# Deferring the next-to-last MoE pass's scatter into the last pass of a hand-synchronised hybrid block kernel, with reassigned PSUM banks and SBUF scratch

A Trainium2 kernel in raw Bass, reviewed for correctness before it was run.

## The reference

~~~python
import math
import jax, jax.numpy as jnp
from jax import lax
import numpy as np
D_MODEL = 1024
BATCH = 1
SEQ = 256
DEPTH = 1
POOL_WIDTH = D_MODEL // 2
POOL_WINDOWS = (2, 4, 8, 16)
N_POOL_GROUPS = 4
POOL_GROUP = POOL_WIDTH // N_POOL_GROUPS
HEAD_DIM = 64
N_Q_HEADS = (D_MODEL // 2) // HEAD_DIM
N_KV_HEADS = N_Q_HEADS // 4
Q_PER_KV = N_Q_HEADS // N_KV_HEADS
ATTN_WIDTH = N_Q_HEADS * HEAD_DIM
KV_WIDTH = N_KV_HEADS * HEAD_DIM
WINDOW = 128
BLOCK = 128
N_BUCKETS = 32
MAX_DISTANCE = 128
N_EXPERTS = 32
TOP_K = 4
D_FF = D_MODEL
SWIGLU_LIMIT = 7.0
SWIGLU_ALPHA = 1.702
RMS_EPS = 1e-5
IN_WIDTH = POOL_WIDTH + ATTN_WIDTH + 2 * KV_WIDTH + 2 * D_MODEL
SPLITS = (POOL_WIDTH,
          POOL_WIDTH + ATTN_WIDTH,
          POOL_WIDTH + ATTN_WIDTH + KV_WIDTH,
          POOL_WIDTH + ATTN_WIDTH + 2 * KV_WIDTH,
          POOL_WIDTH + ATTN_WIDTH + 2 * KV_WIDTH + D_MODEL)
kernel_name = "hybrid_pool_swa_sink_moe"
def rmsnorm(x, g):
    xf = x.astype(jnp.float32)
    y = xf * lax.rsqrt(jnp.mean(xf * xf, axis=-1, keepdims=True) + RMS_EPS)
    return (y * g.astype(jnp.float32)).astype(x.dtype)
def t5_bucket(dist):
    max_exact = N_BUCKETS // 2
    d = np.maximum(dist, 1).astype(np.float32)
    large = max_exact + (np.log(d / max_exact) / math.log(MAX_DISTANCE / max_exact)
                         * (N_BUCKETS - max_exact)).astype(np.int32)
    large = np.minimum(large, N_BUCKETS - 1)
    return np.where(dist < max_exact, dist, large).astype(np.int32)
def multiscale_pool(u, pool_w, pool_scale):
    B, S, _ = u.shape
    ug = u.reshape(B, S, N_POOL_GROUPS, POOL_GROUP).astype(jnp.float32)
    cs = jnp.cumsum(ug, axis=1)
    cs0 = jnp.pad(cs, ((0, 0), (1, 0), (0, 0), (0, 0)))
    pos = jnp.arange(1, S + 1, dtype=jnp.float32)
    means = []
    for g, w in enumerate(POOL_WINDOWS):
        lo = jnp.pad(cs0[:, :S + 1 - w, g], ((0, 0), (w - 1, 0), (0, 0)))
        cnt = jnp.minimum(pos, float(w))[None, :, None]
        means.append((cs[:, :, g] - lo) / cnt)
    z = (jnp.stack(means, axis=2) - ug).astype(u.dtype)
    z = jnp.einsum('bsgc,gcd->bsgd', z, pool_w)
    return z.reshape(B, S, POOL_WIDTH) * pool_scale
def sliding_window_attention(q, k, v, sinks, rel_bias):
    B, S, _ = q.shape
    nb = S // BLOCK
    qb = q.reshape(B, nb, BLOCK, N_KV_HEADS, Q_PER_KV, HEAD_DIM)
    k4 = k.reshape(B, S, N_KV_HEADS, HEAD_DIM)
    v4 = v.reshape(B, S, N_KV_HEADS, HEAD_DIM)
    pad = ((0, 0), (BLOCK, 0), (0, 0), (0, 0))
    kp, vp = jnp.pad(k4, pad), jnp.pad(v4, pad)
    blk = (B, nb, BLOCK, N_KV_HEADS, HEAD_DIM)
    kb = jnp.concatenate([kp[:, :S].reshape(blk), k4.reshape(blk)], axis=2)
    vb = jnp.concatenate([vp[:, :S].reshape(blk), v4.reshape(blk)], axis=2)
    qi = np.arange(BLOCK)[:, None]
    kj = np.arange(2 * BLOCK)[None, :]
    dist = BLOCK + qi - kj
    in_band = (dist >= 0) & (dist < WINDOW)
    bucket = t5_bucket(np.clip(dist, 0, None))
    bias = jnp.transpose(rel_bias[bucket].astype(jnp.float32), (2, 0, 1))
    bias = bias.reshape(N_KV_HEADS, Q_PER_KV, BLOCK, 2 * BLOCK)
    kpos = (np.arange(nb)[:, None, None] - 1) * BLOCK + kj[None]
    mask = in_band[None] & (kpos >= 0)
    scores = jnp.einsum('bnqhgd,bnkhd->bnhgqk', qb, kb,
                        preferred_element_type=jnp.float32) * (HEAD_DIM ** -0.5)
    scores = jnp.where(mask[None, :, None, None], scores + bias[None, None], -1e30)
    sink = jnp.broadcast_to(sinks.astype(jnp.float32).reshape(1, 1, N_KV_HEADS, Q_PER_KV, 1, 1),
                            scores.shape[:-1] + (1,))
    probs = jax.nn.softmax(jnp.concatenate([scores, sink], axis=-1), axis=-1)[..., :-1]
    out = jnp.einsum('bnhgqk,bnkhd->bnqhgd', probs.astype(v.dtype), vb)
    return out.reshape(B, S, ATTN_WIDTH)
def clamped_swiglu(hu):
    glu, lin = hu[..., ::2], hu[..., 1::2]
    glu = jnp.minimum(glu, SWIGLU_LIMIT)
    lin = jnp.clip(lin, -SWIGLU_LIMIT, SWIGLU_LIMIT)
    return glu * jax.nn.sigmoid(SWIGLU_ALPHA * glu) * (lin + 1.0)
def moe(h, w_router, b_router, w_up, b_up, w_down, b_down):
    B, S, D = h.shape
    t = h.reshape(-1, D)
    logits = (t @ w_router + b_router).astype(jnp.float32)
    top_vals, top_idx = lax.top_k(logits, TOP_K)
    top_w = jax.nn.softmax(top_vals, axis=-1)
    gates = jnp.einsum('tk,tke->te', top_w, jax.nn.one_hot(top_idx, N_EXPERTS, dtype=jnp.float32))
    out = jnp.zeros((t.shape[0], D), jnp.float32)
    for e in range(N_EXPERTS):
        act = clamped_swiglu(t @ w_up[e] + b_up[e])
        out = out + gates[:, e:e + 1] * (act @ w_down[e] + b_down[e]).astype(jnp.float32)
    return out.astype(h.dtype).reshape(B, S, D)
def setup_inputs(seed: int = 0) -> dict:
    key = jax.random.key(seed)
    ks = jax.random.split(key, 20)
    f32 = jnp.float32
    n = lambda k, shape, s: jax.random.normal(k, shape, f32) * s
    return {
        "x": n(ks[0], (BATCH, SEQ, D_MODEL), 1.0),
        "norm1_g": 1.0 + n(ks[1], (DEPTH, D_MODEL), 0.02),
        "w_in": n(ks[2], (DEPTH, D_MODEL, IN_WIDTH), D_MODEL ** -0.5),
        "pool_w": n(ks[3], (DEPTH, N_POOL_GROUPS, POOL_GROUP, POOL_GROUP), POOL_GROUP ** -0.5),
        "pool_scale": 1.0 + n(ks[4], (DEPTH, POOL_WIDTH), 0.02),
        "w_pool_proj": n(ks[5], (DEPTH, POOL_WIDTH, D_MODEL), POOL_WIDTH ** -0.5),
        "sinks": n(ks[6], (DEPTH, N_Q_HEADS), 1.0),
        "w_attn_proj": n(ks[7], (DEPTH, ATTN_WIDTH, D_MODEL), ATTN_WIDTH ** -0.5),
        "w_out": n(ks[8], (DEPTH, D_MODEL, D_MODEL), D_MODEL ** -0.5),
        "norm2_g": 1.0 + n(ks[9], (DEPTH, D_MODEL), 0.02),
        "w_router": n(ks[10], (DEPTH, D_MODEL, N_EXPERTS), D_MODEL ** -0.5),
        "b_router": n(ks[11], (DEPTH, N_EXPERTS), 0.01),
        "w_up": n(ks[12], (DEPTH, N_EXPERTS, D_MODEL, 2 * D_FF), D_MODEL ** -0.5),
        "b_up": n(ks[13], (DEPTH, N_EXPERTS, 2 * D_FF), 0.01),
        "w_down": n(ks[14], (DEPTH, N_EXPERTS, D_FF, D_MODEL), D_FF ** -0.5),
        "b_down": n(ks[15], (DEPTH, N_EXPERTS, D_MODEL), 0.01),
        "rel_bias": n(ks[16], (N_BUCKETS, N_Q_HEADS), 0.5),
        "final_g": 1.0 + n(ks[17], (D_MODEL,), 0.02),
    }
def reference(x, norm1_g, w_in, pool_w, pool_scale, w_pool_proj, sinks, w_attn_proj, w_out,
              norm2_g, w_router, b_router, w_up, b_up, w_down, b_down, rel_bias, final_g):
    for l in range(DEPTH):
        h = rmsnorm(x, norm1_g[l])
        u, q, k, v, g_pool, g_attn = jnp.split(h @ w_in[l], SPLITS, axis=-1)
        y_pool = multiscale_pool(u, pool_w[l], pool_scale[l]) @ w_pool_proj[l]
        y_attn = sliding_window_attention(q, k, v, sinks[l], rel_bias) @ w_attn_proj[l]
        mixed = jax.nn.sigmoid(g_pool) * y_pool + jax.nn.sigmoid(g_attn) * y_attn
        x = x + mixed @ w_out[l]
        x = x + moe(rmsnorm(x, norm2_g[l]), w_router[l], b_router[l], w_up[l], b_up[l],
                    w_down[l], b_down[l])
    return rmsnorm(x, final_g)
_drawn_inputs = setup_inputs
def setup_inputs(seed=0):
    import zlib
    import numpy as np
    out = dict(_drawn_inputs(seed))
    spreads = {}
    factors = {'sinks': 2.829, 'b_up': 8.0, 'b_down': 8.0, 'final_g': 2.871}
    for name, (base, spread) in spreads.items():
        noise = np.random.default_rng([zlib.crc32(name.encode()), seed]).standard_normal(out[name].shape)
        drawn = base * np.exp(spread * noise) if base else spread * noise
        out[name] = __import__('jax').numpy.asarray(drawn.astype(out[name].dtype))
    for name, factor in factors.items():
        out[name] = (out[name] * factor).astype(out[name].dtype)
    return out
~~~

## The kernel before

This version passed the check below.

Parts that the change does not touch are left out, as marked.

~~~python
import math
from contextlib import ExitStack
import numpy as np
import concourse.bass as bass
from concourse import mybir
F32 = mybir.dt.float32
I32 = mybir.dt.int32
ALU = mybir.AluOpType
ACT = mybir.ActivationFunctionType
AX = mybir.AxisListType
P = 128
D = 1024
SEQ = 256
TT = SEQ // P
KD = D // P
POOL_WIDTH = 512
POOL_WINDOWS = (2, 4, 8, 16)
NG = len(POOL_WINDOWS)
PAD = max(POOL_WINDOWS)
HEADS, KV_HEADS, HD = 8, 2, 64
ATTN_WIDTH = HEADS * HD
KW = ATTN_WIDTH // P
WINDOW = 128
N_BUCKETS, MAX_DISTANCE = 32, 128
MASKED = -1e30
E, TOP_K = 32, 4
LIMIT, ALPHA, EPS = 7.0, 1.702, 1e-5
SLOTS = P // 2
PASSES = E // 2
ROUNDS = SEQ // SLOTS - 1
LISTED = 16
NJ, CH = 4, 512
CF = CH // 2
UNRANKED = 1024.0
R = 10
SLOT = KD * CH
LANDED = 16
BIAS_PASS = 2
C_U, C_KV, C_Q, C_GP, W_POOL, C_GPA, W_ATTN, C_GA, C_GA2, W_OUT0, W_OUT1 = range(11)
MIXER_LOADS = 11
W_IN_LOAD = [C_U, C_Q, C_KV, C_GP, C_GPA, C_GA, C_GA2]
GATE_POOL_AT = POOL_WIDTH + ATTN_WIDTH + 2 * KV_HEADS * HD
GATE_ATTN_AT = GATE_POOL_AT + D
KK, MH = 4, 2
UP_LOADS = 2 * KK
LOADS = UP_LOADS + 2 * MH
EXPERTS_AT = MIXER_LOADS + 1
ALL_LOADS = EXPERTS_AT + PASSES * LOADS
FIRST, LAST = 0, PASSES - 1
IN_PARTS = ([(FIRST, LOADS - 2), (FIRST, LOADS - 1), (FIRST + 1, 0), (FIRST + 1, 1), (FIRST + 1, 2), (FIRST + 1, 3)]
# ... lines 51 to 75 left out
LANDED_AT, LANDED_LOADS = count_landed()
UNITS = ([(f"xT{m}", "act") for m in range(4)]
# ... lines 78 to 88 left out
UNIT = {name: n for n, (name, _) in enumerate(UNITS)}
# ... lines 90 to 103 left out
def hybrid_block_kernel(nc, x, norm1_g, w_in, pool_w, pool_scale, w_pool_proj, sinks, w_attn_proj,
# ... lines 105 to 109 left out
    skew = nc.dram_tensor("skew", [HEADS, 3 * WINDOW], F32, kind="Internal").ap()
    with ExitStack() as ctx:
        def sb(name, shape, dt=F32):
            return ctx.enter_context(nc.sbuf_tensor(name, shape, dt))
        def sem(name):
            return ctx.enter_context(nc.semaphore(name))
        ring = sb("ring", [P, R, SLOT])
        bank = [ctx.enter_context(nc.psum_tensor(f"bank{i}", [P, CH], F32)) for i in range(8)]
# ... lines 118 to 246 left out
        bias_done, bias_added = sem("bias_done"), sem("bias_added")
        y0_copied, y1_copied = sem("y0_copied"), sem("y1_copied")
        ids_ready = sem("ids_ready")
        pick_ready, spread_ready, rows_ready = sem("pick_ready"), sem("spread_ready"), sem("rows_ready")
        gather_done, xg_copied = sem("gather_done"), sem("xg_copied")
        spreadT_done, spreadT_copied = sem("spreadT_done"), sem("spreadT_copied")
        scatter_done = sem("scatter_done")
        added = sem("added")
        scaled_ready, result0_ready, result1_ready = sem("scaled_ready"), sem("result0_ready"), sem("result1_ready")
        def emptied_at(name):
# ... lines 257 to 259 left out
                return x1T_ready, int(name[4:]) + 5
            if name == "squares":
                return std_ready, 2 * TT
            n = UNIT[name]
            by = UNITS[n][1]
            return emptied[by], sum(b == by for _, b in UNITS[:n + 1])
        def load_at(n):
            return full[n % R], LANDED * (n // R + 1)
        up_banks, down_banks, turn_bank, gather_bank = bank[0:4], bank[4:6], bank[6], bank[7]
        def scatter_bank(q, last):
            return bank[(6, 7, 4, 5)[q] if last else (6, 4, 5, 7)[q]]
        def gate_bufs(j, last):
            at = y if j % 2 and last else swi
            return [at[:, n * CF:(n + 1) * CF] for n in range(3)]
        def slot_of(load):
            return (EXPERTS_AT + load) % R
        block = ctx.enter_context(nc.Block())
        @block.sync
        def _(sp):
            def load_w_in(n, c):
                wide = min(CH, w_in_d.shape[1] - c * CH)
                sp.dma_start(ring[:, n % R, 0:KD * wide].rearrange("p (k n) -> p k n", k=KD),
                             w_in_d[:, c * CH:c * CH + wide].rearrange("(k p) n -> p k n", p=P)).then_inc(full[n % R], LANDED)
            def load_rows(n, src):
                sp.dma_start(ring[:, n % R, :].rearrange("p (k n) -> p k n", n=D),
                             src.rearrange("(k p) n -> p k n", p=P)).then_inc(full[n % R], LANDED)
            def load_expert(slot, load, pair):
# ... lines 287 to 303 left out
            def load_half(slot, g, load, h, landed):
# ... lines 305 to 309 left out
                else:
                    m = (load - UP_LOADS) // 2
                    src = w_down_d[2 * g + e:2 * g + e + 1, m * CH:(m + 1) * CH, :].rearrange("e (p k) n -> p (e k n)", p=P)
                sp.dma_start(ring[:, slot, part], src[:, part]).then_inc(landed, 16)
            def load_tail(n):
                src = w_down_d[2 * LAST:2 * LAST + 2, CH:2 * CH, n * CH:(n + 1) * CH].rearrange("e (p k) n -> p e k n", p=P)
# ... lines 316 to 340 left out
            def wait_freed(g, load):
# ... lines 342 to 347 left out
                elif kk == KK - 1:
                    sp.wait_ge(cols_done, NJ * (g + 1))
                else:
                    sp.wait_ge(up_done, (KK - 1) * g + kk + 1)
# ... lines 352 to 413 left out
        def _(pool):
# ... lines 415 to 435 left out
            for step in range(NG):
# ... lines 437 to 441 left out
                nc.gpsimd.tensor_tensor(dst[:, step:NG, PAD:], src[:, step:NG, PAD:],
                                        src[:, step:NG, PAD - far:PAD + SEQ - far], ALU.add).then_inc(summed, 1)
                src = dst
            for t in range(TT):
# ... lines 446 to 449 left out
            for j in range(NJ):
                glu, lin, sig = gate_bufs(j, True)
                pool.wait_ge(gated_ready, LAST * NJ + (j + 1))
                pool.wait_ge(sigmoid_ready, LAST * NJ + (j + 1))
                nc.gpsimd.tensor_tensor(hid[:, j * CF:(j + 1) * CF], lin, sig, ALU.mult).then_inc(hid_ready, 1)
            pool.wait_ge(extra_ready, 1)
            extras = pool.value_load(n_extra[0:1, 0:1], min_val=0, max_val=LISTED)
            pool.wait_ge(fin_loaded, 16)
            for t in range(TT):
                pool.wait_ge(added, (extras + PASSES) * 4 + (t - 3))
                nc.gpsimd.tensor_tensor(result[:, t, 0:CH], acc[:, t, 0:CH], fin_g[:, 0:CH], ALU.mult).then_inc(scaled_ready, 1)
        @block.scalar
        def _(act):
# ... lines 463 to 477 left out
            for m in range(4):
                act.wait_ge(unit_done, UNIT[f"xT{m}"] + 1)
                nc.scalar.copy(xT[:, 2 * m:2 * m + 2, :].rearrange("p k t -> p (k t)"), bank[UNIT[f"xT{m}"] % 8][:, :]).then_inc(emptied["act"], 1)
            act.dma_start(pwt, pool_w[0].rearrange("g c d -> c g d")).then_inc(pw_loaded, 16)
            act.dma_start(snk, sinks[0].partition_broadcast(P)).then_inc(sinks_loaded, 16)
            act.dma_start(w_rt, w_router[0].rearrange("(k p) e -> p k e", p=P)).then_inc(router_loaded, 16)
            act.dma_start(b_rt[:, :], b_router[0].partition_broadcast(P)).then_inc(router_loaded, 16)
            act.dma_start(g2, norm2_g[0].rearrange("(k p) -> p k", p=P), allow_slow_non_contiguous=True).then_inc(g2_loaded, 16)
            act.dma_start(psc, pool_scale[0].rearrange("(k p) -> p k", p=P), allow_slow_non_contiguous=True).then_inc(psc_loaded, 16)
            act.dma_start(g2x[:, :], norm2_g[0].rearrange("(p k) -> p k", p=P)).then_inc(g2x_loaded, 16)
            for i in range(2):
# ... lines 489 to 515 left out
            for i in range(1, 6, 2):
# ... lines 517 to 519 left out
                dst = dst.rearrange("p h k q -> p (h k q)") if i < 4 else dst.rearrange("p h q -> p (h q)")
                nc.scalar.copy(dst, bank[u % 8][:, :]).then_inc(emptied["act"], 1)
            for c in range(KD - 1, 2 * KD):
                gate_sigmoid(c)
            act.wait_ge(unit_done, UNIT[f"gate_attn{KD - 1}"] + 1)
            nc.scalar.copy(x1T[:, KD // 2:KD, :], xT[:, KD // 2:KD, :]).then_inc(xT_moved, 1)
            link(nc.scalar.activation(warm, eps, ACT.Sqrt))
            for c in range(KD):
# ... lines 528 to 536 left out
            for j in range(4):
                t, half = j % 2, j // 2
                act.wait_ge(unit_done, UNIT[f"back{j}"] + 1)
                nc.scalar.activation(x1r[:, t, :].rearrange("p (k c q) -> p k c q", k=KD, c=KD)[:, :, 4 * half:4 * half + 4, :],
                                     bank[UNIT[f"back{j}"] % 8][:, :].rearrange("p (c k q) -> p k c q", c=4, k=KD), ACT.Copy,
                                     scale=rstd[:, t:t + 1]).then_inc(emptied["act"], 1)
            link(nc.scalar.activation(warm, eps, ACT.Exp))
            for j in range(NJ):
                act.dma_start(bdn[j * E:(j + 1) * E, :], b_down[0][:, j * CF:(j + 1) * CF]).then_inc(bdn_loaded, 16)
            act.wait_ge(centred, 1)
            nc.scalar.activation(expd, dist_max, ACT.Exp).then_inc(expd_ready, 1)
            link(nc.scalar.activation(warm, eps, ACT.Sigmoid))
            def copy_spreadT(g):
                act.wait_ge(spreadT_done, g + 1)
                nc.scalar.copy(spreadT, down_banks[0][:, 0:SEQ]).then_inc(spreadT_copied, 1)
            def copy_hidT(g, m):
                act.wait_ge(hidT_done, g * MH + (m + 1))
                nc.scalar.copy(hidT[:, 4 * m:4 * m + 4, :].rearrange("p k s -> p (k s)"), turn_bank[:, :]).then_inc(hidT_copied, 1)
            def act_pass(g, biased=False, last=False):
                copy_spreadT(g)
                if biased:
                    act.wait_ge(gateT_done, 1)
                    nc.scalar.copy(gateT, down_banks[1][:, 0:SEQ]).then_inc(gateT_copied, 1)
                for j in range(NJ):
                    glu, lin, sig = gate_bufs(j, last)
                    act.wait_ge(glu_ready, g * NJ + (j + 1))
                    nc.scalar.activation(sig, glu, ACT.Sigmoid, scale=ALPHA).then_inc(sigmoid_ready, 1)
                for m in range(MH):
                    copy_hidT(g, m)
                act.wait_ge(down0_done, g + 1)
                nc.scalar.copy(y[:, 0:CH], down_banks[0][:, :]).then_inc(y0_copied, 1)
            for g in range(PASSES):
                act_pass(g, biased=(g == BIAS_PASS), last=(g == LAST))
            act.wait_ge(extra_ready, 1)
            extras = act.value_load(n_extra[0:1, 0:1], min_val=0, max_val=LISTED)
# ... lines 572 to 577 left out
            for n in range(2):
                for t in range(TT):
                    act.wait_ge(added, (extras + PASSES) * 4 + (2 * n + t - 3))
                    link(nc.scalar.activation(squares[:, t, n * CH:(n + 1) * CH], acc[:, t, n * CH:(n + 1) * CH], ACT.Square,
                                              accum_out=ss_half[:, t, n:n + 1]))
# ... lines 583 to 596 left out
        def _(pe):
            def begin(name):
# ... lines 599 to 601 left out
                return bank[n % 8]
            def keep_warm(b, n):
                for _ in range(n):
                    nc.tensor.matmul(b[:, 0:P], ident[:, :], ident[:, :], start=True, stop=True)
            pe.wait_ge(consts, 4)
            keep_warm(bank[UNIT["u1"]], 4)
            pe.wait_ge(g1_loaded, 16)
            nc.tensor.matmul(bank[UNIT["u0"]][:, 0:KD], g1_rows, ident[0:KD, 0:KD], start=True, stop=True).then_inc(g1_turned, 1)
            keep_warm(bank[UNIT["u1"]], 4)
            bs = [begin(f"xT{m}") for m in range(4)]
# ... lines 612 to 625 left out
            b = begin("bias_rows")
            nc.tensor.matmul(b[0:HEADS, 0:3 * WINDOW], rel, bmap, start=True, stop=True).then_inc(unit_done, 1)
            def chunk(n, wide=CH):
                return ring[:, n % R, 0:KD * wide].rearrange("p (k n) -> p k n", k=KD)
# ... lines 630 to 669 left out
            for blk, keys, groups in ((1, 2 * WINDOW, ((0, 1, 2, 3), (4, 5, 6, 7))), (0, WINDOW, (tuple(range(8)),))):
                for n, hs in enumerate(groups):
                    bs = [begin(f"scores{blk}_{2 * n + odd}") for odd in range(2)]
                    for at, h in enumerate(hs):
# ... lines 674 to 677 left out
                        if at >= len(hs) - 2:
                            ins.then_inc(unit_done, 1)
            def gated(kind, at, w_load, rhs, channels, rhs_ready):
                for c in channels:
                    n = W_IN_LOAD[(at + c * P) // CH]
# ... lines 683 to 772 left out
            pe.wait_ge(x1sq_ready, KD)
            squares_part(x1sq[1], False).then_inc(unit_done, 2)
            add_logits().then_inc(logits_done, 1)
            turn_back(0, [1, 2, 3]).then_inc(unit_done, 1)
# ... lines 777 to 783 left out
            nc.tensor.matmul(b[:, E:2 * E], ones, chosen[:, 0, :], start=True, stop=False)
            nc.tensor.matmul(b[:, E:2 * E], before, chosen[:, 1, :], start=False, stop=True).then_inc(unit_done, 1)
            b = begin("served")
            nc.tensor.matmul(b[:, 0:E], ones, chosen[:, 0, :], start=True, stop=False)
            nc.tensor.matmul(b[:, 0:E], ones, chosen[:, 1, :], start=False, stop=True).then_inc(unit_done, 1)
            def gather(g, lo, hi, b, done):
                pe.wait_ge(pick_ready, g + 1)
# ... lines 791 to 800 left out
            def turn_gate():
                pe.wait_ge(gate4_ready, 1)
                for t in range(TT):
                    ins = nc.tensor.transpose(down_banks[1][:, t * P:(t + 1) * P], gate4[:, t].rearrange("p j e -> p (j e)"), ident[:, :])
                ins.then_inc(gateT_done, 1)
            def down_bias(t):
                for j in range(NJ):
                    ins = nc.tensor.matmul(bank[4 + j][:, t * CF:(t + 1) * CF], gateT[j * E:(j + 1) * E, t * P:(t + 1) * P], bdn[j * E:(j + 1) * E, :],
                                           start=True, stop=True)
                ins.then_inc(bias_done, 1)
            def up_bias(g):
                pe.wait_ge(rows_ready, g + 1)
                for j in range(NJ):
                    nc.tensor.matmul(up_banks[j][:, :], row_buf[j * E:(j + 1) * E, 0:P], bup[j * E:(j + 1) * E, :], start=True,
                                     stop=False, skip_group_check=True)
            def turn_hid(g, m, pairs):
                pe.wait_ge(hid_ready, g * NJ + (NJ if pairs else 2 * (m + 1)))
                if m >= 1:
                    pe.wait_ge(hidT_copied, g * MH + m)
                for c in range(4):
                    part = hid[:, 4 * m + c::KD] if pairs else hid[:, m * CH + c:(m + 1) * CH:4]
                    ins = nc.tensor.transpose(turn_bank[:, c * P:(c + 1) * P], part, ident[:, :])
                ins.then_inc(hidT_done, 1)
            def scatter(g, q, last=False, parts=1):
                t, n = q % 2, q // 2
                for i in range(parts):
                    part = slice(i * CH // parts, (i + 1) * CH // parts)
                    if t == 0:
                        pe.wait_ge(*((y0_copied, g + 1) if n == 0 else (y1_copied, 2 * g + (2 if parts == 1 else i + 1))))
                    ins = nc.tensor.matmul(scatter_bank(q, last)[:, part], spreadT[:, t * P:(t + 1) * P],
                                           y[:, n * CH + part.start:n * CH + part.stop], start=True, stop=True)
                ins.then_inc(scatter_done, 1)
            def finish_pass_before(g):
                pe.wait_ge(xg_copied, g * 2 + 1)
                gather(g, 4, 8, gather_bank, gather_done)
                for q in range(4):
                    if q == 3:
                        pe.wait_ge(xg_copied, g * 2 + 2)
                    scatter(g - 1, q)
            def pe_pass(g, slot_load, following, split=False, first=False, second=False, pairs=False, biased=False, later=False):
                def up(k, j, w):
                    for e in range(2):
                        ins = nc.tensor.matmul(up_banks[j][e * SLOTS:(e + 1) * SLOTS, :], xgT[:, k, e * SLOTS:(e + 1) * SLOTS],
                                               w[e].rearrange("p (k n) -> p k n", k=2)[:, k % 2, j * CH:(j + 1) * CH],
                                               start=False, stop=(k == KD - 1), skip_group_check=True)
                    return ins
                for kk in range(KK):
                    if split and kk == KK - 1 or second and kk <= 1:
                        w = [ring[:, slot_of(g * LOADS + 2 * kk + e), :] for e in range(2)]
                    else:
                        w = [slot_load(2 * kk + e) for e in range(2)]
                    if first:
                        if kk == 0:
                            pe.wait_ge(begun_copied, 1)
                        if kk == 1:
                            pe.wait_ge(xg_copied, 1)
                        if kk == 2:
                            turn_spread(g)
                            pe.wait_ge(xg_copied, 2)
                    elif kk % 2 == 0:
                        pe.wait_ge(xg_copied, g * 2 + (kk // 2 + 1))
                    if not first and kk == 2:
                        pe.wait_ge(added, g * 4)
                        turn_spread(g)
                    if biased and kk == 2:
                        turn_gate()
                    if biased and kk == 3:
                        pe.wait_ge(bdn_loaded, 16 * NJ)
                        pe.wait_ge(spreadT_copied, g + 1)
                        pe.wait_ge(gateT_copied, 1)
                        for t in range(TT):
                            down_bias(t)
                    if kk < KK - 1:
                        for k in (2 * kk, 2 * kk + 1):
                            if second and kk <= 1:
                                pe.wait_ge((second_landed + third_landed)[k], 32)
                            for j in range(NJ):
                                ins = up(k, j, w)
                            if first:
                                ins.then_inc((rows_freed, up_done, rows2_freed, up_done, rows3_freed, up_done)[k], 1)
                            if first and k == 0:
                                pe.wait_ge(*emptied_at("served"))
                                gather(g, 2, 4, turn_bank, gather_done)
                            if first and k == 2:
                                gather(g, 4, 8, gather_bank, gather_done)
                        if not first:
                            ins.then_inc(up_done, 1)
                        if later and kk == 0:
                            finish_pass_before(g)
                    elif split:
                        for k in (2 * kk, 2 * kk + 1):
                            pe.wait_ge(last_up_landed[k % 2], 32)
                            for j in range(NJ):
                                ins = up(k, j, w)
                                if k == KD - 1:
                                    ins.then_inc(cols_done, 1)
                    else:
                        for j in range(NJ):
                            for k in (2 * kk, 2 * kk + 1):
                                ins = up(k, j, w)
                            ins.then_inc(cols_done, 1)
                if biased:
                    pe.wait_ge(bias_added, 2)
                if following and pairs:
                    gather(g + 1, 0, 4, gather_bank, gather_done)
                turn_hid(g, 0, pairs)
                if following and not pairs:
                    gather(g + 1, 0, 4, gather_bank, gather_done)
                if split:
                    keep_warm(gather_bank, 5)
                    turn_hid(g, 1, pairs)
                pe.wait_ge(hidT_copied, g * MH + 1)
                pe.wait_ge(spreadT_copied, g + 1)
                def down(k, n, w):
                    for e in range(2):
                        ins = nc.tensor.matmul(down_banks[n][e * SLOTS:(e + 1) * SLOTS, :], hidT[:, k, e * SLOTS:(e + 1) * SLOTS], w[e],
                                               start=(k == 0), stop=(k == KD - 1), skip_group_check=True)
                    return ins
                if split:
                    w = [ring[:, slot_of(g * LOADS + UP_LOADS + e), :].rearrange("p (k n) -> p k n", k=4) for e in range(2)]
                else:
                    w = [slot_load(UP_LOADS + e).rearrange("p (k n) -> p k n", k=4) for e in range(2)]
                for k in range(4):
                    if split and k % 2 == 0:
                        pe.wait_ge(last_down_landed[k // 2], 32)
                    if split and k == 0:
                        pe.wait_ge(hidT_copied, g * MH + 2)
                    for n in range(2):
                        ins = down(k, n, [w[e][:, k, n * CH:(n + 1) * CH] for e in range(2)])
                ins.then_inc(down_done, 1)
                if not split:
                    turn_hid(g, 1, pairs)
                pe.wait_ge(hidT_copied, g * MH + 2)
                if split:
                    last = [ring[:, slot_of(g * LOADS + LOADS - 2 + n), :].rearrange("p (e k n) -> p e k n", e=2, n=CH) for n in range(2)]
                    pe.wait_ge(tail_landed[0], 32)
                    for k in range(4, 8):
                        ins = down(k, 0, [last[0][:, e, k % 4, :] for e in range(2)])
                    ins.then_inc(down0_done, 1)
                    pe.wait_ge(tail_landed[1], 32)
                    for k in (4, 5):
                        down(k, 1, [last[1][:, e, k % 4, :] for e in range(2)])
                    for q in (0, 1):
                        scatter(g, q, last=True)
                    pe.wait_ge(tail_landed[2], 32)
                    for k in (6, 7):
                        ins = down(k, 1, [last[1][:, e, k % 4, :] for e in range(2)])
                    ins.then_inc(down_done, 1)
                    for q in (2, 3):
                        scatter(g, q, last=True, parts=2)
                else:
                    if first:
                        for h in range(2):
                            pe.wait_ge(early_landed[h], 32)
                        w = [ring[:, slot_of(LOADS - 2 + e), :].rearrange("p (k n) -> p k n", k=4) for e in range(2)]
                    else:
                        w = [slot_load(UP_LOADS + 2 + e).rearrange("p (k n) -> p k n", k=4) for e in range(2)]
                    for n in range(2):
                        for k in range(4, 8):
                            ins = down(k, n, [w[e][:, k % 4, n * CH:(n + 1) * CH] for e in range(2)])
                        ins.then_inc((down0_done, down_done)[n], 1)
                    if following:
                        up_bias(g + 1)
                    else:
                        for q in range(4):
                            scatter(g, q)
            pe.wait_ge(*emptied_at("back3"))
            keep_warm(gather_bank, 2)
            gather(0, 0, 2, gather_bank, begun)
            pe.wait_ge(bup_loaded, 16 * NJ)
            up_bias(0)
            def main_load(g):
# ... lines 973 to 985 left out
            with pe.If(extras > 0):
                with pe.Fori(0, extras) as t:
                    def slot_load(load):
# ... lines 989 to 992 left out
                        return ring[:, slot, :]
                    pe.wait_ge(added, (t + PASSES) * 4)
                    gather(t + PASSES, 0, 4, gather_bank, gather_done)
                    gather(t + PASSES, 4, 8, turn_bank, gather_done)
# ... lines 997 to 1001 left out
        def _(dve):
# ... lines 1003 to 1079 left out
            def gated(kind, c, n):
# ... lines 1081 to 1085 left out
                else:
# ... lines 1087 to 1089 left out
                    dve.wait_ge(*emptied_at(f"{kind}{c}"))
                    nc.vector.tensor_tensor(mixedT[:, c, :], mixedT[:, c, :], swi[:, 2 * CF:3 * CF], ALU.add).then_inc(mixed_ready, 1)
            for c in range(KD - 1):
                gated("gate_pool", c, c)
# ... lines 1094 to 1112 left out
            for c in range(KD):
# ... lines 1114 to 1116 left out
                else:
                    dve.wait_ge(unit_done, UNIT[f"outT{c - 4}"] + 1)
                nc.vector.tensor_tensor(x1T[:, c, :], x1T[:, c, :], b[:, (c // 4) * SEQ:(c // 4 + 1) * SEQ], ALU.add).then_inc(x1T_ready, 1)
                if 1 <= c < KD - 1:
                    dve.wait_ge(x1sq_ready, c + 1)
                    if c >= 2:
                        dve.wait_ge(x1sq_added, c - 1)
                    nc.vector.tensor_tensor(sq_sum, sq_sum, x1sq[c % 2], ALU.add).then_inc(x1sq_added, 1)
            dve.wait_ge(consts, 9)
            b = bank[UNIT["logits"] % 8]
            dve.wait_ge(parts_done, 1)
            nc.vector.tensor_copy(parts, b[:, 0:SEQ]).then_inc(parts_copied, 1)
            dve.wait_ge(std_ready, 2 * TT)
            nc.vector.reciprocal(rstd[:, 0:TT], std[:, 0:TT]).then_inc(rstd_ready, TT)
# ... lines 1131 to 1149 left out
            link(ins)
            nc.vector.tensor_tensor(chosen, above, equal, ALU.add).then_inc(chosen_ready, 1)
            nc.vector.tensor_tensor(dist_max, logits, top[:, :, 0:1].broadcast_to([P, TT, E]), ALU.subtract).then_inc(centred, 1)
            dve.wait_ge(chosen_ready, 1)
            b = unit("ranks")
            empties(nc.vector.scalar_tensor_tensor(rank[:, :, :].rearrange("p t e -> p (t e)"), chosen.rearrange("p t e -> p (t e)"),
                                                   -UNRANKED, b[:, 0:2 * E], ALU.mult, ALU.add))
            dve.wait_ge(*emptied_at("ranks"))
            pick4 = pick.rearrange("p t (e s) -> p t e s", e=2)
# ... lines 1159 to 1165 left out
                two = bass.ds(pair * 2, 2)
                dve.wait_ge(pick_ready, g + 1)
                nc.vector.tensor_tensor(spread4, pick4, gate[:, :, two].unsqueeze(3).broadcast_to([P, TT, 2, SLOTS]),
                                        ALU.mult).then_inc(spread_ready, 1)
            def build_rows(pair):
                nc.vector.tensor_copy(rows, ident_e[:, bass.ds(pair * 2, 2)].unsqueeze(2).broadcast_to([P, 2, SLOTS])).then_inc(rows_ready, 1)
            def scale_xg(lo, hi, b):
                return nc.vector.tensor_tensor(xgT[:, lo:hi, :], b[:, 0:(hi - lo) * P].rearrange("p (k s) -> p k s", k=hi - lo),
                                               g2x[:, lo:hi].unsqueeze(2).broadcast_to([P, hi - lo, P]), ALU.mult)
            def copy_xg(g, n, b):
                dve.wait_ge(gather_done, g * 2 + (n + 1))
                scale_xg(4 * n, 4 * n + 4, b).then_inc(xg_copied, 1)
            def add(q, last=False):
                t, n = q % 2, q // 2
                nc.vector.tensor_tensor(acc[:, t, n * CH:(n + 1) * CH], acc[:, t, n * CH:(n + 1) * CH],
                                        scatter_bank(q, last)[:, :], ALU.add).then_inc(added, 1)
            def add_bias(t):
                dve.wait_ge(bias_done, TT)
                for j in range(NJ):
                    ins = nc.vector.tensor_tensor(acc[:, t, j * CF:(j + 1) * CF], acc[:, t, j * CF:(j + 1) * CF],
                                                  bank[4 + j][:, t * CF:(t + 1) * CF], ALU.add)
                ins.then_inc(bias_added, 1)
            def prepare(g):
                build_pick(g + 1)
                dve.wait_ge(up_done, KK - 1 if g == FIRST else g * (KK - 1) + 1)
                build_rows(g + 1)
                dve.wait_ge(spreadT_done, g + 1)
                build_spread(g + 1, g + 1)
            def dve_pass(g, following, last=False):
                for j in range(NJ):
                    glu, lin, sig = gate_bufs(j, last)
                    sets = 2 if last else 1
                    dve.wait_ge(cols_done, g * NJ + (j + 1))
                    if j >= sets:
                        dve.wait_ge(hid_ready, g * NJ + (j + 1 - sets))
                    pairs = up_banks[j][:, :].rearrange("p (f two) -> p f two", two=2)
                    nc.vector.tensor_scalar(glu, pairs[:, :, 0], LIMIT, None, ALU.min).then_inc(glu_ready, 1)
                    nc.vector.tensor_scalar(lin, pairs[:, :, 1], -LIMIT, LIMIT, ALU.max, ALU.min).then_inc(lin_ready, 1)
                    dve.wait_ge(lin_ready, g * NJ + (j + 1))
                    nc.vector.scalar_tensor_tensor(lin, lin, 1.0, glu, ALU.add, ALU.mult).then_inc(gated_ready, 1)
                    if last:
                        continue
                    dve.wait_ge(gated_ready, g * NJ + (j + 1))
                    dve.wait_ge(sigmoid_ready, g * NJ + (j + 1))
                    nc.vector.tensor_tensor(hid[:, j * CF:(j + 1) * CF], lin, sig, ALU.mult).then_inc(hid_ready, 1)
                if following:
                    copy_xg(g + 1, 0, gather_bank)
                def copy_y1():
                    dve.wait_ge(down_done, g * MH + MH)
                    for i in range(2):
                        part = slice(i * CF, (i + 1) * CF)
                        nc.vector.tensor_copy(y[:, CH + part.start:CH + part.stop], down_banks[1][:, part]).then_inc(y1_copied, 1)
                if not last:
                    copy_y1()
                if following:
                    copy_xg(g + 1, 1, gather_bank)
                for q in range(4):
                    if last and q == 2:
                        copy_y1()
                    dve.wait_ge(scatter_done, g * 4 + (q + 1))
                    add(q, last)
            build_pick(0)
            dve.wait_ge(g2x_loaded, 16)
            empties(nc.vector.tensor_copy(served[:, :], unit("served")[:, 0:E]))
            build_rows(0)
            dve.wait_ge(begun, 1)
            scale_xg(0, 2, gather_bank).then_inc(begun_copied, 1)
            dve.wait_ge(expd_ready, 1)
            link(nc.vector.tensor_tensor(expd, expd, chosen, ALU.mult))
            link(nc.vector.tensor_reduce(gsum, expd, AX.X, ALU.add))
            link(nc.vector.reciprocal(ginv, gsum))
            nc.vector.tensor_tensor(gate[:, :, :], expd, ginv.unsqueeze(2).broadcast_to([P, TT, E]), ALU.mult).then_inc(gates_ready, 1)
            dve.wait_ge(gates_ready, 1)
            nc.vector.tensor_copy(gate4, gate[:, :, :].unsqueeze(2).broadcast_to([P, TT, NJ, E])).then_inc(gate4_ready, 1)
            dve.wait_ge(gather_done, 1)
            scale_xg(2, 4, turn_bank).then_inc(xg_copied, 1)
            build_spread(0, 0)
            copy_xg(0, 1, gather_bank)
            n_codes = ROUNDS * PASSES
            code, want, left = extra[:, 0:n_codes], extra[:, 48:48 + n_codes], extra[:, 96:96 + n_codes]
            fuller, best, live = extra[:, 144:160], extra[:, 160:176], extra[:, 176:192]
            count, code_i, round_i = extra[:, 192:193], extra[:, 208:224].bitcast(I32), extra[:, 224:240].bitcast(I32)
            nc.vector.tensor_scalar(code, ids0[:, 0:n_codes], -1.0, n_codes - UNRANKED, ALU.mult, ALU.add)
            dve.wait_ge(*emptied_at("served"))
            both = served[:, :].rearrange("p (g e) -> p g e", e=2)
# ... lines 1251 to 1277 left out
            with dve.If(extras > 0):
                with dve.Fori(0, extras) as t:
                    pair = dve.value_load(x_pair[0:1, bass.ds(t, 1)], min_val=0, max_val=PASSES - 1)
                    nc.vector.tensor_scalar(ids[:, :], ids0[:, :], x_off[:, bass.ds(t, 1)], None, ALU.add).then_inc(ids_ready, 1)
                    dve.wait_ge(ids_ready, t + 1)
                    build_pick(pair)
# ... lines 1284 to 1296 left out
_INS = ["x", "norm1_g", "w_in", "pool_w", "pool_scale", "w_pool_proj", "sinks", "w_attn_proj", "w_out", "norm2_g",
        "w_router", "b_router", "w_up", "b_up", "w_down", "b_down", "rel_bias", "final_g"]
def kernel(**inputs):
# ... lines 1300 to 1303 left out
    for name in _INS:
        a = np.ascontiguousarray(inputs[name])
        arrays[f"in_{name}"] = a
        args.append(nc.dram_tensor(f"in_{name}", a.shape, mybir.dt.from_np(a.dtype), kind="ExternalInput").ap())
    arrays["in_buckets"] = bucket_map()
    args.append(nc.dram_tensor("in_buckets", arrays["in_buckets"].shape, F32, kind="ExternalInput").ap())
    out = nc.dram_tensor("out", (1, SEQ, D), F32, kind="ExternalOutput").ap()
# ... lines 1311 to 1314 left out
~~~

## The change

The change takes the scatter matmuls of pass 14 out of the early part of pass 15, where they sat between the up-projection matmuls. They run instead while the gates of pass 15 are computed, in place of the dummy warm-up matmuls. They write the four up-projection banks as VectorE finishes reading each one. To keep pass 14's `y` and `spreadT` alive that long, the last pass puts its odd gate buffers in `m_buf` and its transposed spread matrix in `gateT`. Pass 15's own first two scatters move behind its last down-projection matmul, where its other two already stood.

~~~diff
--- before.py
+++ after.py
@@ -268,10 +268,12 @@
         up_banks, down_banks, turn_bank, gather_bank = bank[0:4], bank[4:6], bank[6], bank[7]
         def scatter_bank(q, last):
             return bank[(6, 7, 4, 5)[q] if last else (6, 4, 5, 7)[q]]
         def gate_bufs(j, last):
-            at = y if j % 2 and last else swi
+            at = m_buf if j % 2 and last else swi
             return [at[:, n * CF:(n + 1) * CF] for n in range(3)]
+        def spreadT_of(last):
+            return gateT if last else spreadT
         def slot_of(load):
             return (EXPERTS_AT + load) % R
         block = ctx.enter_context(nc.Block())
         @block.sync
@@ -545,16 +547,16 @@
                 act.dma_start(bdn[j * E:(j + 1) * E, :], b_down[0][:, j * CF:(j + 1) * CF]).then_inc(bdn_loaded, 16)
             act.wait_ge(centred, 1)
             nc.scalar.activation(expd, dist_max, ACT.Exp).then_inc(expd_ready, 1)
             link(nc.scalar.activation(warm, eps, ACT.Sigmoid))
-            def copy_spreadT(g):
+            def copy_spreadT(g, last=False):
                 act.wait_ge(spreadT_done, g + 1)
-                nc.scalar.copy(spreadT, down_banks[0][:, 0:SEQ]).then_inc(spreadT_copied, 1)
+                nc.scalar.copy(spreadT_of(last), down_banks[0][:, 0:SEQ]).then_inc(spreadT_copied, 1)
             def copy_hidT(g, m):
                 act.wait_ge(hidT_done, g * MH + (m + 1))
                 nc.scalar.copy(hidT[:, 4 * m:4 * m + 4, :].rearrange("p k s -> p (k s)"), turn_bank[:, :]).then_inc(hidT_copied, 1)
             def act_pass(g, biased=False, last=False):
-                copy_spreadT(g)
+                copy_spreadT(g, last)
                 if biased:
                     act.wait_ge(gateT_done, 1)
                     nc.scalar.copy(gateT, down_banks[1][:, 0:SEQ]).then_inc(gateT_copied, 1)
                 for j in range(NJ):
@@ -820,25 +822,29 @@
                 for c in range(4):
                     part = hid[:, 4 * m + c::KD] if pairs else hid[:, m * CH + c:(m + 1) * CH:4]
                     ins = nc.tensor.transpose(turn_bank[:, c * P:(c + 1) * P], part, ident[:, :])
                 ins.then_inc(hidT_done, 1)
-            def scatter(g, q, last=False, parts=1):
+            def scatter(g, q, last=False, parts=1, late=False):
                 t, n = q % 2, q // 2
                 for i in range(parts):
                     part = slice(i * CH // parts, (i + 1) * CH // parts)
                     if t == 0:
                         pe.wait_ge(*((y0_copied, g + 1) if n == 0 else (y1_copied, 2 * g + (2 if parts == 1 else i + 1))))
-                    ins = nc.tensor.matmul(scatter_bank(q, last)[:, part], spreadT[:, t * P:(t + 1) * P],
+                    to = up_banks[q] if late else scatter_bank(q, last)
+                    ins = nc.tensor.matmul(to[:, part], spreadT_of(last)[:, t * P:(t + 1) * P],
                                            y[:, n * CH + part.start:n * CH + part.stop], start=True, stop=True)
                 ins.then_inc(scatter_done, 1)
             def finish_pass_before(g):
                 pe.wait_ge(xg_copied, g * 2 + 1)
                 gather(g, 4, 8, gather_bank, gather_done)
-                for q in range(4):
+                for q in range(4 if g < LAST else 0):
                     if q == 3:
                         pe.wait_ge(xg_copied, g * 2 + 2)
                     scatter(g - 1, q)
             def pe_pass(g, slot_load, following, split=False, first=False, second=False, pairs=False, biased=False, later=False):
+                def scatter_late(g, q):
+                    pe.wait_ge(lin_ready, g * NJ + q + 1)
+                    scatter(g - 1, q, late=True)
                 def up(k, j, w):
                     for e in range(2):
                         ins = nc.tensor.matmul(up_banks[j][e * SLOTS:(e + 1) * SLOTS, :], xgT[:, k, e * SLOTS:(e + 1) * SLOTS],
                                                w[e].rearrange("p (k n) -> p k n", k=2)[:, k % 2, j * CH:(j + 1) * CH],
@@ -859,9 +865,9 @@
                             pe.wait_ge(xg_copied, 2)
                     elif kk % 2 == 0:
                         pe.wait_ge(xg_copied, g * 2 + (kk // 2 + 1))
                     if not first and kk == 2:
-                        pe.wait_ge(added, g * 4)
+                        pe.wait_ge(*((y0_copied, g) if split else (added, g * 4)))
                         turn_spread(g)
                     if biased and kk == 2:
                         turn_gate()
                     if biased and kk == 3:
@@ -902,14 +908,18 @@
                 if biased:
                     pe.wait_ge(bias_added, 2)
                 if following and pairs:
                     gather(g + 1, 0, 4, gather_bank, gather_done)
+                if split:
+                    scatter_late(g, 0)
                 turn_hid(g, 0, pairs)
                 if following and not pairs:
                     gather(g + 1, 0, 4, gather_bank, gather_done)
                 if split:
-                    keep_warm(gather_bank, 5)
+                    scatter_late(g, 1)
+                    scatter_late(g, 2)
                     turn_hid(g, 1, pairs)
+                    scatter_late(g, 3)
                 pe.wait_ge(hidT_copied, g * MH + 1)
                 pe.wait_ge(spreadT_copied, g + 1)
                 def down(k, n, w):
                     for e in range(2):
@@ -939,14 +949,14 @@
                     ins.then_inc(down0_done, 1)
                     pe.wait_ge(tail_landed[1], 32)
                     for k in (4, 5):
                         down(k, 1, [last[1][:, e, k % 4, :] for e in range(2)])
-                    for q in (0, 1):
-                        scatter(g, q, last=True)
                     pe.wait_ge(tail_landed[2], 32)
                     for k in (6, 7):
                         ins = down(k, 1, [last[1][:, e, k % 4, :] for e in range(2)])
                     ins.then_inc(down_done, 1)
+                    for q in (0, 1):
+                        scatter(g, q, last=True)
                     for q in (2, 3):
                         scatter(g, q, last=True, parts=2)
                 else:
                     if first:
@@ -1174,12 +1184,12 @@
                                                g2x[:, lo:hi].unsqueeze(2).broadcast_to([P, hi - lo, P]), ALU.mult)
             def copy_xg(g, n, b):
                 dve.wait_ge(gather_done, g * 2 + (n + 1))
                 scale_xg(4 * n, 4 * n + 4, b).then_inc(xg_copied, 1)
-            def add(q, last=False):
+            def add(q, last=False, late=False):
                 t, n = q % 2, q // 2
                 nc.vector.tensor_tensor(acc[:, t, n * CH:(n + 1) * CH], acc[:, t, n * CH:(n + 1) * CH],
-                                        scatter_bank(q, last)[:, :], ALU.add).then_inc(added, 1)
+                                        (up_banks[q] if late else scatter_bank(q, last))[:, :], ALU.add).then_inc(added, 1)
             def add_bias(t):
                 dve.wait_ge(bias_done, TT)
                 for j in range(NJ):
                     ins = nc.vector.tensor_tensor(acc[:, t, j * CF:(j + 1) * CF], acc[:, t, j * CF:(j + 1) * CF],
@@ -1214,15 +1224,20 @@
                     dve.wait_ge(down_done, g * MH + MH)
                     for i in range(2):
                         part = slice(i * CF, (i + 1) * CF)
                         nc.vector.tensor_copy(y[:, CH + part.start:CH + part.stop], down_banks[1][:, part]).then_inc(y1_copied, 1)
-                if not last:
-                    copy_y1()
+                if last:
+                    for q in range(4):
+                        dve.wait_ge(scatter_done, (g - 1) * 4 + (q + 1))
+                        add(q, late=True)
+                copy_y1()
                 if following:
                     copy_xg(g + 1, 1, gather_bank)
+                if following and g + 1 == LAST:
+                    return
+                if last:
+                    dve.wait_ge(added, g * 4)
                 for q in range(4):
-                    if last and q == 2:
-                        copy_y1()
                     dve.wait_ge(scatter_done, g * 4 + (q + 1))
                     add(q, last)
             build_pick(0)
             dve.wait_ge(g2x_loaded, 16)
~~~

## The check

The check is the build for the chip, then a run in the instruction-level simulator with its race detector on. The run must end, and the outputs must be finite and agree with the reference within bounds. The ways it can end:

A. it passes
B. a data race: two accesses to the same memory (SBUF, PSUM or DRAM) that nothing orders, a PSUM bank conflict among them
C. a semaphore race: a wait that different increments can meet, or an increment or clear that is not ordered with a wait and can change what the wait sees
D. deadlock or hang: instructions wait on each other for ever, whether the build finds the cycle, the simulator stops, or the run times out
E. NaN or inf turns up in an output or on the way
F. wrong values: finite, but they differ from the reference by more than the check allows
G. a read of memory that was never written or still holds another tile's data, or an access out of bounds
H. the build refuses the kernel: no space, an operand or instruction that the hardware rules do not allow, or a check of the builder such as low-precision accumulation
I. the chip stops the program with an error

## The review, before the run

Only the instructions of g = 14 and g = 15 change, so the counts below use PASSES = 16, NJ = 4, MH = 2.

**Up banks reused as scatter targets.** In pass 15 VectorE reads `up_banks[j]` twice, for `glu` and then for `lin`. The second read carries `lin_ready`. PE waits `pe.wait_ge(lin_ready, g * NJ + q + 1)`, which is 61 to 64, so bank q is written only after both reads of bank q. VectorE may then be reading bank q+1, a different bank. The matmul uses `start=True, stop=True` over the full bank, so old up sums are overwritten. Nothing writes banks 0–3 again until the extras loop, which waits `added >= (t + PASSES) * 4`.

**`y` of pass 14.** `scatter(14, q, late=True)` waits `y0_copied >= 15` and `y1_copied >= 30`, exactly the counts after pass 14. Pass 15 overwrites `y` only after `down0_done >= 16` (ScalarE) and `down_done >= 32` (VectorE). PE signals both after all four late scatters. The gates no longer touch `y`.

**`spreadT` against `gateT`.** Late scatters call `spreadT_of(False)`, and pass 15 scatters call `spreadT_of(True)`. ScalarE writes `gateT` after `spreadT_done >= 16`. PE waits `spreadT_copied >= 16` before the down matmuls, hence before any pass 15 scatter. The earlier visible use of `gateT`, in `down_bias` at pass 2, precedes that transpose in PE order. The shape [128, 256] fits both uses.

**Bank 4 at `turn_spread(15)`.** The old wait `added >= 60` protected the scatter result in bank 4. That bank now holds only pass 14's down result, whose reader signals `y0_copied = 15`, and the new wait is `(y0_copied, g)` = 15. Keeping the old wait here would deadlock, and it is gone for `split`.

**Banks 6 and 7.** Pass 14's scatters no longer use them. `turn_hid(15, 0)` follows the wait `hidT_copied >= 30` in pass 14. The last scatter into bank 6 follows `hidT_copied >= 32`, and the one into bank 7 follows `xg_copied >= 32`. For q = 2 and 3, banks 4 and 5 are covered by `y0_copied >= 16` and `y1_copied >= 31`, then 32.

**Counts of `scatter_done` and `added`.** After pass 13 both stand at 56. `dve_pass(14)` returns before its adds, and pass 15 waits for 57–60 and adds, giving 60. `dve.wait_ge(added, g * 4)` = 60 then orders the read-modify-write of `acc`. Pass 15's adds bring the count to 64. The Pool and ScalarE tail waits of 61–64 still name the right add.

**Deadlock.** VectorE finishes all four gates before waiting for scatter 57. Its waits inside the gates need TensorE's columns (`cols_done`), its own `lin_ready` and Pool's product, which needs `gated_ready` and `sigmoid_ready`. ScalarE's first sigmoid needs `spreadT_done = 16`, issued at kk = 2. `turn_hid(15, 1)` precedes late scatter 3, but it needs only `hid_ready = 64` and `hidT_copied = 31`. Then `copy_y1` waits `down_done = 32`, which PE reaches without any later VectorE step. No cycle exists.

**Extras loop.** `late`, `last` and `split` are false there, and `following` is false, so `g + 1 == LAST` is not evaluated on a runtime value. The loop uses `spreadT` as before.

**Gate buffers.** Two sets alternate, `swi` and `m_buf`. For j = 2 and 3, VectorE waits for `hid_ready` 61 and 62, Pool's last reads of each set. ScalarE writes `sig` after `glu_ready`.

**Numerics and build.** The order of sums into `acc` is unchanged. The scatter is the first matmul without `skip_group_check` on the up banks after an up group. That group ends with `stop` on both halves, and the down banks already follow a similar pattern.

**Least trusted place.** `m_buf` is defined in the omitted lines. It must be at least 768 columns wide, two-dimensional, and hold no live view once the odd gates of pass 15 write it, such as `fin_g`, `gateT` or gather data. A live view there could show as a race or as wrong values. `gateT` carries the same smaller doubt. Nothing visible contradicts either choice.

Chances: A 0.77, B 0.10, C 0.02, D 0.03, E 0.01, F 0.03, G 0.01, H 0.02, I 0.01.

Forecast: A

## The result

The version passed the check. It also gave the right result on a Trainium2 chip.

## An earlier try

An earlier version of this change failed with a data race:

~~~text
RaceCondition: Single-core race (core 0)
READ(acc) without proper synchronization with prior op WRITE(acc) which is DVE instruction #566, but this READ is only synchronized with DVE instructions through #565.
Prior Instruction I-5674 : DVE TensorTensor wait:S[scatter_done]>=57 out=[dt.float32@acc_set:[[2048, 128], [1, 512]]] in=[dt.float32@acc_set:[[2048, 128], [1, 512]], dt.float32@bank0_set:[[512, 128], [1, 512]]] op=AluOpType.add  update:S[added]++1
Current Instruction I-5685 : DVE TensorTensor wait:S[scatter_done]>=61 out=[dt.float32@acc_set:[[2048, 128], [1, 512]]] in=[dt.float32@acc_set:[[2048, 128], [1, 512]], dt.float32@bank6_set:[[512, 128], [1, 512]]] op=AluOpType.add  update:S[added]++1
~~~

From that version to this one:

~~~diff
--- before.py
+++ after.py
@@ -1223,27 +1223,25 @@
                 def copy_y1():
                     dve.wait_ge(down_done, g * MH + MH)
                     for i in range(2):
                         part = slice(i * CF, (i + 1) * CF)
                         nc.vector.tensor_copy(y[:, CH + part.start:CH + part.stop], down_banks[1][:, part]).then_inc(y1_copied, 1)
                 if last:
                     for q in range(4):
                         dve.wait_ge(scatter_done, (g - 1) * 4 + (q + 1))
                         add(q, late=True)
+                copy_y1()
                 if following:
-                    copy_y1()
                     copy_xg(g + 1, 1, gather_bank)
                 if following and g + 1 == LAST:
                     return
                 if last:
-                    copy_y1()
-                if not following and not last:
-                    copy_y1()
+                    dve.wait_ge(added, g * 4)
                 for q in range(4):
                     dve.wait_ge(scatter_done, g * 4 + (q + 1))
                     add(q, last)
             build_pick(0)
             dve.wait_ge(g2x_loaded, 16)
             empties(nc.vector.tensor_copy(served[:, :], unit("served")[:, 0:E]))
             build_rows(0)
             dve.wait_ge(begun, 1)
             scale_xg(0, 2, gather_bank).then_inc(begun_copied, 1)
~~~

## Which parts matter

Each of these was run through the same check:

- the change without its part at lines 863 to 906 (from `pe.wait_ge(added, g * 4)`) of the kernel before: deadlocked ("DeadlockException: Deadlock detected! / simulate(): machine quiescent with 19 timeline(s) still parked — deadlock: /   core 0 I-1008: parked on SemWait { wait: SyncWait { sync_type: semaphore, id: 206, ant_name: Some("spreadT_done"), wait_mode: sem_ge_imm, wait_value: Some(16), wait_reg: None }, receive_overhead_ns: 8 }")
- the change without its part at lines 949 to 1224 (from `for q in (2, 3):`) of the kernel before: deadlocked ("DeadlockException: Deadlock detected! / simulate(): machine quiescent with 22 timeline(s) still parked — deadlock: /   core 0 I-1010: parked on SemWait { wait: SyncWait { sync_type: semaphore, id: 174, ant_name: Some("glu_ready"), wait_mode: sem_ge_imm, wait_value: Some(61), wait_reg: None }, receive_overhead_ns: 8 }")

## Why

**The read-modify-write of `acc`.** In pass 15 VectorE makes two rounds of adds on the same slices of `acc`: the late adds of pass 14, then pass 15's own. The order of the code does not make that safe. The Trainium skill's page "VectorE: DVE Perf Modes" says that one VectorE instruction may read stale what the one just before it wrote, when no semaphore stands between them. Here other VectorE work lies between the two adds of a slice, and the race detector still asks for the semaphore.

Before the change, the needed link went through TensorE. At `kk == 2` TensorE waited `added >= g * 4`, then turned the spread and later issued the scatters on which VectorE waits. So VectorE's `scatter_done` wait also covered its own earlier adds. For `split`, the change replaces that wait with `(y0_copied, g)`, and the link is lost.

The earlier try shows this. The first late add waits for 14·4 + 1 = 57 and reads bank 0. The first of pass 15's own adds waits for 15·4 + 1 = 61 and reads bank 6. Both touch the same 512 columns of `acc`, and the detector reported a race. The new line `dve.wait_ge(added, g * 4)` waits for 60, which counts in all four late adds. The rest of that edit leaves one `copy_y1()` on each path, in the same place, so the wait is what repaired it.

**The weaker wait at `turn_spread`.** It must be weaker. `dve_pass(14)` now returns before its adds, so `added` stays at 56. In TensorE's order the old wait for 60 stands at `kk == 2` of pass 15, ahead of the `kk == 3` matmuls that raise `cols_done` to 61. In VectorE's order the wait for `cols_done` 61 stands ahead of the late adds. TensorE would wait for VectorE's adds, and VectorE for TensorE's columns.

The run without lines 863 to 906 deadlocked, with a waiter on `spreadT_done` 16; the visible one is `copy_spreadT` of pass 15. That part also holds `scatter_late(g, 0)`, but TensorE reaches it only after `turn_spread(15)`, so its absence cannot hold `spreadT_done` below 16; the old wait can.

The weaker wait is also enough for bank 4. Pass 14 no longer scatters there, and the copy of its down result raises `y0_copied` to 15.

**VectorE's early return.** Without lines 949 to 1224, VectorE stays in `dve_pass(14)` waiting for `scatter_done` 57. TensorE sends scatter 57 only after `lin_ready` 61, and VectorE raises that in `dve_pass(15)`, which follows the wait. The reported waiter on `glu_ready` 61 is the sigmoid behind that cycle. The part also re-adds pass 15's first two scatters; the run does not show their share.

**Up banks as targets.** `pe.wait_ge(lin_ready, g * NJ + q + 1)` gives 61 to 64, one per bank. `lin_ready` comes from VectorE's second and last read of the up sums in `up_banks[q]`. Waiting on `glu_ready` instead would let the scatter write while `lin` is being read (not run).

**`y` and the spread matrix.** Both of pass 14 must live until its late scatters. The odd gate buffers move to `m_buf`. ScalarE's pass 15 copy goes to `gateT` through `spreadT_of(last)`. The new contents of `y` wait for `down0_done` 16 and `down_done` 32, which TensorE raises after the late scatters. Leaving `at = y`, or copying into `spreadT`, would overwrite live operands (not run).

**Banks 4 to 7 in pass 15.** The scatters wait for `hidT_copied` 32, `xg_copied` 32, `y0_copied` 16, then `y1_copied` 31 and 32 before writing banks 6, 7, 4 and 5.

**Not settled.** The definitions of `m_buf` and `gateT` are left out. The copy in pass 2 shows that `gateT` takes 256 columns; for the size of `m_buf` and for what else lives in either buffer, only the passing runs speak. Whether this input enters the extras loop is not shown.

## On a chip

A simulator pass leaves open how a missing same-engine order or an overlap on a PSUM bank would come out on silicon; the skill pages on VectorE and PSUM say these can give stale or wrong data. This version gave the right result on a Trainium2 chip, but the earlier try is not shown to have been run there. The speed effect of replacing the warm-up matmuls is not shown either.

## The review in hindsight

The forecast of A was right. The deciding step was the count around `acc`: "`dve.wait_ge(added, g * 4)` = 60 then orders the read-modify-write of `acc`". The earlier try, whose only effective difference is that wait, failed at exactly this pair of adds.

The review also said of the old wait at `turn_spread(15)` that "Keeping the old wait here would deadlock, and it is gone for `split`". The run without that part deadlocked, with a waiter that fits.

One real gap is that the review did not say why the `acc` wait is newly needed. The old `pe.wait_ge(added, g * 4)` had carried that order through TensorE. The review treated that wait only as the guard of bank 4 and a source of deadlock. The two remarks stand apart, although the second wait pays for the removal of the first. Its doubts about `m_buf` and `gateT` concerned lines left out and were properly marked.

## What to carry to other kernels

When a wait is weakened or removed to let work move later, list every pair of accesses it ordered, including those it ordered at second hand through another engine. Two read-modify-writes of the same slice of a buffer on the same VectorE still need a wait or an explicit drain between them, as the earlier try's race shows. When work is deferred across passes, move its producer, its consumer and each wait that counts it together: both runs with a part left out deadlocked.
